# A change to a kernel

A Trainium2 kernel in Tile. Each change is traced through the code before it is run; then its result is given, and at the end why.

## The inputs

From the reference program:

~~~python
D_MODEL = 1024
BATCH = 1
SEQ = 512
DEPTH = 1
PLE_DIM = 256
EPS = 1e-6
GLA_HEADS = 4
GLA_DK = D_MODEL // 2 // GLA_HEADS
GLA_DV = D_MODEL // GLA_HEADS
GLA_RANK = 16
GLA_TAU = 16.0
GLA_CHUNK = 64
GLA_QK_W = GLA_HEADS * GLA_DK
GLA_V_W = GLA_HEADS * GLA_DV
ATT_GROUPS = ((128, 1), (512, 4), (2048, 16))
ATT_HEADS_PER_GROUP = 4
ATT_HEAD_DIM = 128
N_ATT_GROUPS = len(ATT_GROUPS)
N_ATT_HEADS = N_ATT_GROUPS * ATT_HEADS_PER_GROUP
ATT_W = ATT_HEADS_PER_GROUP * ATT_HEAD_DIM
ATT_BLOCK = 128
REL_BUCKETS = 32
REL_MAX_DIST = 2048
D_FF = 4 * D_MODEL
NEG_INF = -1e30
SPLIT_SIZES = (GLA_QK_W, GLA_QK_W, GLA_V_W, GLA_V_W, GLA_RANK,
               N_ATT_GROUPS * 3 * ATT_W, 2 * D_MODEL)
IN_COLS = sum(SPLIT_SIZES)
DEPTH_2 = 2
CHUNK = 64
A_HEADS = 4
A_WIDTH = D_MODEL
A_HEAD_DIM = A_WIDTH // A_HEADS
CONV_WIDTH = 4
B_HEADS = 8
B_WIDTH = D_MODEL
B_HEAD_DIM = B_WIDTH // B_HEADS
SB_BLOCK = 128
POOL_WINDOWS = (2, 4, 8, 16)
C_GROUPS = len(POOL_WINDOWS)
def setup_inputs(seed=0):
    out = dict(first_inputs(seed))
    for name, value in second_inputs(seed + 1).items():
        if name != "x":
            out[name + "_2"] = value
    return out
def setup_inputs(seed=0):
    import zlib
    import numpy as np
    out = dict(_drawn_inputs(seed))
    spreads = {}
    factors = {'ln1': 2.82,
     'b_a': 2.754,
     'gla_gn': 5.937,
     'ln3': 200.0,
     'post_norm_g_2': 2.889,
     'bias_i_2': 64.0,
     'head_norm_g_2': 4.201,
     'ln2': 7.067,
     'p': 3.075,
     'w_pp': 3.098,
     'w_pg': 4.45}
    for name, (base, spread) in spreads.items():
        noise = np.random.default_rng([zlib.crc32(name.encode()), seed]).standard_normal(out[name].shape)
        drawn = base * np.exp(spread * noise) if base else spread * noise
        out[name] = __import__('jax').numpy.asarray(drawn.astype(out[name].dtype))
    for name, factor in factors.items():
        out[name] = (out[name] * factor).astype(out[name].dtype)
    return out
~~~

## The kernel

This version passes the check below. Parts that the changes do not touch are left out, as marked.

~~~python
import math
from collections import deque
from contextlib import ExitStack
import numpy as np
import concourse.bass as bass
import concourse.tile as tile
from concourse import mybir
from concourse._compat import with_exitstack
F32 = mybir.dt.float32
F32R = mybir.dt.float32r
I32 = mybir.dt.int32
AF = mybir.ActivationFunctionType
ALU = mybir.AluOpType
P = 128
T = 512
D = 1024
KT = D // P
EPS = 1e-6
NEG = -1e30
EXPLN = "natural_log_exp_and_others"
A_Q, A_K, A_V, A_R, A_HA, A_ATT, A_GATE = 0, 512, 1024, 2048, 3072, 3088, 7696
B_QA, B_KA, B_VA, B_OA, B_ZA, B_IA, B_FA, B_QB, B_KB, B_VB, B_ZB = (
    0, 1024, 2048, 3072, 4096, 5120, 5124, 5128, 6152, 7176, 8200)
D_FF = 4096
C_W = 2048
POOL_WINDOWS = (2, 4, 8, 16)
VEC_SPEC = [("ln1", 8), ("ln2", 8), ("ln3", 8), ("ln_f", 8), ("pre_norm_g_2", 16),
            ("post_norm_g_2", 16), ("gla_gn", 8), ("b_a", 4), ("head_norm_g_2", 8),
            ("pool_scale_2", 16), ("conv_qk_2", 64)]
VOFF = {}
_o = 0
for _n, _w in VEC_SPEC:
    VOFF[_n] = _o
    _o += _w
NVEC = _o
WIDE = ((512, 0), (384, 128), (256, 256), (256, 256))
PLACE = ((0, 0), (1, 0), (2, 0), (2, 256))
BANKN = (512, 384, 512)
ALL = slice(0, T)
HALVES = (slice(0, T // 2), slice(T // 2, T))
SLOTS = {'e': 44, 's': 16, 'r': 16}
KIND = {"attention": "s", "gla": "r", "stick": "s", "mlstm": "r", "ml_out": "r", "ml_gates": "r"}
TAIL = 2
ROUNDS = "a0 z0 a1 a2 z1 a3 z2 z3"
BANKS = 2
NCONST = P + 64 + P
PAD = 88
AHEAD = 4
POOLSQ = 1
PIECES = slice(0, 256), slice(256, 1024)
HEAD = [("x", 0), ("w", 0), ("x", 1), ("w", 1)] + [("x", k) for k in range(2, KT)]
LAG = {'attention': (2, 5, 2), 'gla': (2, 3, 1, 2, 4), 'ml_gates': (5,), 'mlstm': (4, 0, 2), 'ml_out': (1, 0), 'stick': (0, 3, 3)}
QBANKS, PER_SLOT = 4, 2
RAW_BUFS, HL_BUFS = 3, 4
BIASW = (383, 255, 255)
N_ONEHOT = sum(BIASW)
def zs(t):
    return t.rearrange("p (i z) -> p z i", z=4)
class Net:
    def __init__(self, ctx, tc, io):
        self.tc, self.nc, self.io = tc, tc.nc, io
        self.sb = ctx.enter_context(tc.tile_pool(name="sb", bufs=1))
        self.ps = ctx.enter_context(tc.tile_pool(name="ps", bufs=1, space=bass.MemoryType.PSUM))
        self.dr = ctx.enter_context(tc.tile_pool(name="dr", bufs=1, space=bass.MemoryType.DRAM))
        self.n = 0
        self.blocks = []
        self.prog = []
        self.side = deque()
        self.jobs = deque()
        self.raw, self.hl = {}, {}
        self.nd = self.ns = 0
        self.taps = {}
        self.kind = "e"
    def _nm(self):
        self.n += 1
        return f"t{self.n}"
    def S(self, n=T, dt=F32, p=P, kind=None):
        k = kind or self.kind
        return self.sb.tile([p, n], dt, name=self._nm(), tag=k, bufs=SLOTS[k])
    def M(self, n=16, p=P):
        return self.sb.tile([p, n], F32, name=self._nm(), tag="m", bufs=24)
    def C(self, shape, dt=F32):
        nm = "c" + self._nm()
        return self.sb.tile(shape, dt, name=nm, tag=nm, bufs=1)
    def MM(self):
        return self.ps.tile([P, T], F32, name=self._nm(), tag="mm", bufs=4)
    def Q(self):
        return self.ps.tile([P, T], F32, name=self._nm(), tag="q", bufs=4)
    def tap(self, name, ap):
        if name in self.io:
            self.nc.sync.dma_start(self.io[name], ap)
    pin = False
    def pinned(self, ins):
        return self.tc.keep_in_program_order(ins) if self.pin else ins
    def act(self, out, in_, func, **kw):
        self.pinned(self.nc.scalar.activation(out, in_, func, **kw))
    def log1pexp(self, outs, ins, bias=0.0):
        last = None
        for o, x in zip(outs, ins):
            last = self.nc.scalar.activation(o, x, AF.Abs, bias=bias)
        with self.tc.issue_after(last.ins):
            last = self.nc.scalar.preload_act_table_set(EXPLN)
        with self.tc.issue_after(last.ins):
            for o in outs:
                last = self.nc.scalar.activation(o, o, AF.Exp, scale=-1.0)
        with self.tc.issue_after(last.ins):
            for o in outs:
                self.act(o, o, AF.Ln, bias=1.0)
    def tt(self, out, a, b, op):
        self.pinned(self.nc.vector.tensor_tensor(out, a, b, op=op))
    def mul(self, out, a, b):
        self.tt(out, a, b, ALU.mult)
    def add(self, out, a, b):
        self.tt(out, a, b, ALU.add)
    def sub(self, out, a, b):
        self.tt(out, a, b, ALU.subtract)
    def stt(self, out, a, s, b, op0=ALU.mult, op1=ALU.mult):
        self.pinned(self.nc.vector.scalar_tensor_tensor(out, a, s, b, op0=op0, op1=op1))
    def ts(self, out, a, s1, op0, s2=None, op1=None):
        if op1 is None:
            self.nc.vector.tensor_scalar(out, a, s1, None, op0=op0)
        else:
            self.nc.vector.tensor_scalar(out, a, s1, s2, op0=op0, op1=op1)
    def mm(self, out, lhsT, rhs, start, stop):
        self.nc.tensor.matmul(out, lhsT, rhs, start=start, stop=stop, skip_group_check=True)
    def vec(self, name, j):
        o = VOFF[name] + j
        return self.vecs[:, o:o + 1]
    def split(self, x, kind=None):
        h, l = (self.S(dt=F32R, p=x.shape[0], kind=kind) for _ in range(2))
        self.act(h, x, AF.Copy)
        self.sub(l, x, h.bitcast(F32))
        return h, l
    def split_n(self, x, n):
        h = self.S(dt=F32R)
        l = self.S(dt=F32R) if 2 * n > T else h[:, n:]
        self.act(h[:, 0:n], x[:, 0:n], AF.Copy)
        self.sub(l[:, 0:n], x[:, 0:n], h[:, 0:n].bitcast(F32))
        return h[:, 0:n], l[:, 0:n]
    def cols(self, pair, lo, n):
        return pair[0][:, lo:lo + n], pair[1][:, lo:lo + n]
    def at(self, tiles, j):
        b, lo = PLACE[j]
        return tiles[b][:, lo:lo + WIDE[j][0]]
    def at2(self, pairs, j):
        b, lo = PLACE[j]
        return self.cols(pairs[b], lo, WIDE[j][0])
    def causal(self, t, j, op):
        base = WIDE[j][1] - j * P
        n = P - base
        self.nc.gpsimd.affine_select(t[:, 0:n], t[:, 0:n], pattern=[[1, n]], compare_op=op, fill=0.0,
                                     base=base, channel_multiplier=-1)
    def split_scaled(self, x, g, pair=None, sl=ALL):
        h, l = pair or (self.S(dt=F32R), self.S(dt=F32R))
        self.act(h[:, sl], x[:, sl], AF.Copy, scale=g)
        self.stt(l[:, sl], x[:, sl], g, h[:, sl].bitcast(F32), ALU.mult, ALU.subtract)
        return h, l
    def load_chunk(self, j):
        while self.nd <= min(j, len(self.units) - 1):
            t = self.sb.tile([P, 1024], F32, name=self._nm(), tag="raw", bufs=RAW_BUFS)
            self.nc.sync.dma_start(t, self.io["wstream"][self.nd])
            self.raw[self.nd] = t
            self.nd += 1
    def split_chunk(self, j):
        while self.ns <= min(j, len(self.units) - 1):
            self.load_chunk(self.ns)
            raw = self.raw.pop(self.ns)
            h = self.sb.tile([P, 1024], F32R, name=self._nm(), tag="wh", bufs=HL_BUFS)
            l = self.sb.tile([P, 1024], F32R, name=self._nm(), tag="wl", bufs=HL_BUFS)
            self.act(h, raw, AF.Copy)
            self.sub(l, raw, h.bitcast(F32))
            self.hl[self.ns] = (h, l)
            self.ns += 1
            self.load_chunk(self.ns - 1 + RAW_BUFS)
    def load(self, dst, src):
        self.tc.keep_in_program_order(self.nc.sync.dma_start(dst, src))
    def unit(self, blocks, emit, evac=None, pre=None, byhalf=False):
        return {"blocks": blocks, "emit": emit, "evac": evac, "pre": pre, "byhalf": byhalf}
    def group(self, *units, joint=8, halves=False):
        self.prog.append(("units", units, (joint, halves)))
    def go(self, gen):
        self.prog.append(("go", gen, None))
    def wait(self):
        self.prog.append(("wait", None, None))
    def do(self, fn):
        self.prog.append(("do", fn, None))
    def use(self, n, slots):
        self.held.append([self.slot + slots, n])
    def take(self, n):
        e = [1 << 30, n]
        self.held.append(e)
        return e
    def give(self, e, slots):
        e[0] = self.slot + slots
    def step(self, e):
        self.kind = KIND[e["gen"].__name__]
        try:
            y = next(e["gen"])
        except StopIteration:
            self.side.remove(e)
            return
        finally:
            self.kind = "e"
        e["at"], e["need"] = self.slot + y[0], y[1]
        e["if"] = y[2] if len(y) > 2 else None
    def pump(self):
        self.slot += 1
        done = 0
        for e in list(self.side):
            busy = sum(n for t, n in self.held if t > self.slot)
            if e["at"] <= self.slot and busy + e["need"] <= QBANKS and (e["if"] is None or e["if"]()):
                self.step(e)
                done += 1
                if done == PER_SLOT:
                    break
        self.held = [h for h in self.held if h[0] > self.slot]
    def run(self):
        self.units = [u for kind, us, _ in self.prog if kind == "units" for u in us]
        self.slot, self.held, self.side = 0, [], []
        i = 0
        for kind, x, how in self.prog:
            if kind == "go":
                e = {"gen": x}
                self.side.append(e)
                self.step(e)
            elif kind == "wait":
                while self.side:
                    self.pump()
            elif kind == "do":
                x()
            else:
                m = len(x)
                self.split_chunk(i + HL_BUFS - 1)
                for _ in range(m):
                    self.pump()
                    if self.jobs:
                        self.jobs.popleft()()
                joint, halves = how
                hl = [self.hl.pop(i + q) for q in range(m)]
                for sl in HALVES if halves else (ALL,):
                    lists = [u["emit"](*hl[q], *((sl,) if halves else ())) for q, u in enumerate(x)]
                    for k in range(max(len(l) for l in lists)):
                        for l in lists[:joint]:
                            if k < len(l):
                                for f in l[k]:
                                    f()
                    for l in lists[joint:]:
                        for fs in l:
                            for f in fs:
                                f()
                    for u in x:
                        if u["byhalf"] and u["evac"]:
                            u["evac"](sl)
                for u in x:
                    if u["pre"]:
                        u["pre"]()
                for u in x:
                    if not u["byhalf"] and u["evac"]:
                        u["evac"]()
                i += m
    def fm(self, wname, lead, col, xs, evac, k0=0, hold=None, first=True, last=True, pre=None, byhalf=False):
        st = hold if hold is not None else {}
        def emit(h, l, sl=ALL):
            fresh = first and (sl.start == 0 or byhalf > 1)
            if fresh:
                st["ps"] = self.MM()
            ps = st["ps"][:, sl]
            out = []
            for k in range(8):
                xh, xl = (t[:, sl] for t in xs[k0 + k])
                wh, wl = h[:, k * P:(k + 1) * P], l[:, k * P:(k + 1) * P]
                s, e = fresh and k == 0, last and k == 7
                out.append([
                    lambda ps=ps, a=wh, b=xh, s=s: self.mm(ps, a, b, s, False),
                    lambda ps=ps, a=wh, b=xl: self.mm(ps, a, b, False, False),
                    lambda ps=ps, a=wl, b=xh, e=e: self.mm(ps, a, b, False, e)])
            return out
        ev = (lambda *sl: evac(st["ps"], *sl)) if last else None
        blocks = [(wname, lead, (k0 + k) * P, col, P) for k in range(8)]
        return self.unit(blocks, emit, ev, pre, byhalf)
    def narrow(self, name, xs, evac, pre=None, bank=None):
        st = {}
        def emit(h, l, sl=ALL):
            if sl.start == 0:
                st["ps"] = (bank or self.MM)()
                hv, lv = (t.rearrange("p (k c) -> p k c", c=P)[:, :, 64:] for t in (h, l))
                self.nc.gpsimd.tensor_copy(hv, lv)
            ps = st["ps"][:, sl]
            out = []
            for k in range(8):
                xh, xl = (t[:, sl] for t in xs[k])
                w, s = h[:, k * P:(k + 1) * P], k == 0 and sl.start == 0
                out.append([
                    lambda a=w, b=xh, s=s: self.mm(ps, a, b, s, False),
                    lambda a=w, b=xl, e=k == 7: self.mm(ps, a, b, False, e)])
            return out
        def both(out, r):
            n = out.shape[0]
            t = self.S(p=n)
            self.mul(out, st["ps"][0:n, :], r[0:n, :])
            self.mul(t, st["ps"][64:64 + n, :], r[64:64 + n, :])
            self.add(out, out, t)
        return self.unit([(name, 0, k * P, 0, P) for k in range(8)], emit, lambda: evac(both), pre)
    def fm_multi(self, wname, lead, col, nt, nk, xs, evac, k0=0, bank=None):
        st = {}
        def emit(h, l):
            st["ps"] = [(bank or self.MM)() for _ in range(nt)]
            out = []
            for n in range(nt):
                ps = st["ps"][n]
                for k in range(nk):
                    o = (n * nk + k) * P
                    xh, xl = xs[k0 + k]
                    wh, wl = h[:, o:o + P], l[:, o:o + P]
                    s, e = k == 0, k == nk - 1
                    out.append([
                        lambda ps=ps, a=wh, b=xh, s=s: self.mm(ps, a, b, s, False),
                        lambda ps=ps, a=wh, b=xl: self.mm(ps, a, b, False, False),
                        lambda ps=ps, a=wl, b=xh, e=e: self.mm(ps, a, b, False, e)])
            return out
        def ev():
            for n in range(nt):
                evac(n, st["ps"][n])
        blocks = [(wname, lead, (k0 + k) * P, col + n * P, P) for n in range(nt) for k in range(nk)]
        return self.unit(blocks, emit, ev)
    def tok(self, pieces, xs, z, evac, nk=8):
        st, fs = {}, {}
        parts = nk // 2
        def sel(x, j):
            if z:
                return x.rearrange("p (i z) -> p z i", z=4)[:, j]
            return x[:, j * P:(j + 1) * P]
        def mk(part):
            def emit(h, l):
                if part == 0:
                    st["ps"] = [self.MM() for _ in range(4)]
                for k in range(2):
                    xh, xl = xs[part * 2 + k]
                    w = slice(k * T, (k + 1) * T)
                    for j in range(4):
                        s = part == 0 and k == 0
                        e = part == parts - 1 and k == 1
                        fs[part, k, j] = lambda o=st["ps"][j], a=(sel(xh, j), sel(xl, j)), b=(h[:, w], l[:, w]), s=s, e=e: (
                            self.mm3(o, a, b, s, e))
                if part < parts - TAIL:
                    return [[fs[part, k, j] for j in range(4)] for k in range(2)]
                if part < parts - 1:
                    return [[]]
                return [[fs[p, k, j] for p in range(parts - TAIL, parts) for k in range(2)]
                        + [lambda j=j: evac(j, st["ps"][j])] for j in range(4)]
            return emit
        us = []
        for part in range(parts):
            b = [(name, lead, (part * 2 + k) * P, col, n) for k in range(2) for name, lead, col, n in pieces]
            us.append(self.unit(b, mk(part)))
        for u in us[:parts - TAIL]:
            self.group(u)
        self.group(*us[parts - TAIL:])
    def mm3(self, out, a, b, start, stop):
        (ah, al), (bh, bl) = a, b
        self.mm(out, ah, bh, start, False)
        self.mm(out, ah, bl, False, stop and al is None)
        if al is not None:
            self.mm(out, al, bh, False, stop)
    def rnorm(self, pair, n):
        ps = self.Q()
        self.mm3(ps, (self.onesr, None), pair, True, True)
        r = self.S()
        self.rsq(r, ps, n)
        return r
    def sums(self, ps, col, accs, js=range(4), first=True):
        for j in js:
            for i, a in enumerate(accs):
                self.mm(ps[:, col + j:col + j + 1], a[:, j * P:(j + 1) * P], self.ones[:, 0:1],
                        first and j == js[0] and i == 0, i == len(accs) - 1)
    def rsq(self, out, in_, n):
        self.act(out, in_, AF.Sqrt, scale=1.0 / n, bias=self.eps)
        self.nc.vector.reciprocal(out, out)
    def rtoken(self, accs, n, out, js=range(4)):
        ps = self.Q()
        self.sums(ps, 0, accs, js)
        c = slice(js[0], js[-1] + 1)
        self.rsq(out[:, c], ps[:, c], n)
    def rspread(self, r, js=range(4)):
        ps = self.Q()
        for j in js:
            self.mm(ps[:, j * P:(j + 1) * P], r[:, j:j + 1].broadcast_to((P, P)), self.ident, j == js[0], True)
        return ps
    def spread(self, r):
        t = self.S()
        self.act(t, self.rspread(r), AF.Copy)
        return t
    def accum(self, st, key, sq, last):
        if key not in st:
            st[key] = sq
        elif last:
            self.add(st[key], st[key], sq)
        else:
            self.nc.gpsimd.tensor_tensor(st[key], st[key], sq, op=ALU.add)
    def silu_psum(self, ps, r):
        z = self.S()
        self.mul(z, ps, r)
        self.act(z, z, AF.Silu)
        return z
    def setup(self):
        nc, io = self.nc, self.io
        self.eps = self.C([P, 1])
        nc.vector.memset(self.eps, EPS)
        self.M(1)
        self.C([P, PAD])
        for k in "esr":
            self.S(kind=k)
        for t, n in (("raw", RAW_BUFS), ("wh", HL_BUFS), ("wl", HL_BUFS)):
            self.sb.tile([P, 1024], F32 if t == "raw" else F32R, name=self._nm(), tag=t, bufs=n)
        self.act(self.M(1), self.eps, AF.Square)
        self.vecs = self.C([P, NVEC])
        nc.sync.dma_start(self.vecs, io["vecs"])
        self.xt = [self.S() for _ in range(KT)]
        for j in range(2):
            self.raw[j] = self.sb.tile([P, 1024], F32, name=self._nm(), tag="raw", bufs=RAW_BUFS)
            self.hl[j] = tuple(self.sb.tile([P, 1024], F32R, name=self._nm(), tag=t, bufs=HL_BUFS)
                               for t in ("wh", "wl"))
        self.nd = self.ns = 2
        for what, k in HEAD:
            if what == "x":
                nc.sync.dma_start(self.xt[k], io["xT"][k * P:(k + 1) * P, :])
            else:
                for j in range(2):
                    nc.sync.dma_start(self.raw[j][:, PIECES[k]], io["wstream"][j][:, PIECES[k]])
        self.load_chunk(AHEAD)
        consts = self.C([P, NCONST])
        nc.sync.dma_start(consts, io["consts"])
        self.ident = consts[:, 0:P]
        self.icnt = consts[:, P:P + 64]
        self.cmask = consts[:, P + 64:].bitcast(I32)
        self.ones = self.C([P, P])
        self.onesr = self.C([P, P], F32R)
        self.smask = self.C([P, T])
        nc.vector.memset(self.ones, 1.0)
        nc.vector.tensor_copy(self.onesr, self.ones)
        nc.vector.memset(self.smask, 1.0)
        nc.vector.memset(self.smask.rearrange("p (c k) -> p c k", k=P)[:, :, 0:1], 0.0)
    def layer_a(self):
        nc = self.nc
        self.xs = [None] * KT
        st = {}
        def prologue():
            self.setup()
            self.pin = True
            for what, k in HEAD:
                if what == "x":
                    self.xs[k] = self.split_scaled(self.xt[k], self.vec("ln1", k))
                else:
                    for j in range(2):
                        h, l = (t[:, PIECES[k]] for t in self.hl[j])
                        r = self.raw[j][:, PIECES[k]]
                        self.act(h, r, AF.Copy)
                        self.sub(l, r, h.bitcast(F32))
            self.split_chunk(2)
            self.pin = False
            for k in range(KT):
                sq = self.S()
                if k < POOLSQ:
                    nc.gpsimd.tensor_tensor(sq, self.xt[k], self.xt[k], op=ALU.mult)
                else:
                    self.act(sq, self.xt[k], AF.Square)
                self.accum(st, "acc", sq, k >= POOLSQ)
            self.xt = None
        self.do(prologue)
        def norm1():
            acc = st["acc"]
            ps = self.Q()
            self.sums(ps, 0, (acc,))
            av = acc.rearrange("p (i z) -> p z i", z=4)
            for j in range(4):
                self.mm(ps[:, 4 + j:5 + j], av[:, j], self.ones[:, 0:1], False, True)
            self.rtok = self.M(8)
            self.rsq(self.rtok, ps[:, 0:8], D)
            self.r1 = self.spread(self.rtok)
        xs = self.xs
        AT = [{"q": [None] * 3, "k": [None] * 3} for _ in range(4)]
        VT = [None] * 3
        def qk_unit(h, g, which, pre=None):
            col = A_ATT + g * 1536 + (0 if which == "q" else 512) + h * P
            def evac(ps):
                t = self.S()
                o, ps, r = (t, ps, self.r1) if g == 0 else (
                    t.rearrange("p (z i) -> p z i", z=4), zs(ps), zs(self.r1))
                if which == "q":
                    self.stt(o, ps, P ** -0.5, r)
                else:
                    self.mul(o, ps, r)
                AT[h][which][g] = t
            return self.fm("w_in", 0, col, xs, evac, pre=pre)
        def v_units(g):
            VT[g] = [None] * 4
            def evac(j, ps):
                VT[g][j] = self.S()
                o = 4 if g else 0
                self.act(VT[g][j], ps, AF.Copy, scale=self.rtok[:, o + j:o + j + 1])
            self.tok([("w_in", 0, A_ATT + g * 1536 + 1024, T)], xs, g > 0, evac)
        def qk_head(h, pre=None):
            self.group(qk_unit(h, 0, "q", pre), qk_unit(h, 0, "k"), qk_unit(h, 1, "q"), joint=2)
            self.group(qk_unit(h, 1, "k"))
            for w in "qk":
                self.group(qk_unit(h, 2, w))
        def qk_head1(h):
            for g in range(3):
                for w in "qk":
                    self.group(qk_unit(h, g, w))
        self.oatt = [None] * 4
        qk_head(0, norm1)
        self.do(self.bias_tables)
        for g in range(3):
            v_units(g)
        self.go(self.attention(0, AT, VT))
        qk_head1(1)
        self.go(self.attention(1, AT, VT))
        qk_head1(2)
        self.go(self.attention(2, AT, VT))
        qk_head1(3)
        self.go(self.attention(3, AT, VT))
        G = {"v": [[None, None] for _ in range(4)], "q": [None] * 4, "k": [None] * 4,
             "sr": [None] * 8}
        def ha_evac(both):
            t = self.S(p=16)
            both(t, self.r1)
            G["ha"], G["wa2"] = self.split(t), self.split(self.wa2)
        self.group(self.narrow("ha", xs, ha_evac))
        for c in range(2):
            def evac(j, ps, c=c):
                G["v"][j][c] = self.S()
                self.act(G["v"][j][c], ps, AF.Copy, scale=self.rtok[:, j:j + 1])
            self.tok([("w_in", 0, A_V + c * T, T)], xs, False, evac)
        self.og = [None] * 8
        for h in range(4):
            for nm, base in (("q", A_Q), ("k", A_K)):
                def evac(ps, nm=nm, h=h):
                    t = self.S()
                    self.mul(t, ps, self.r1)
                    G[nm][h] = t
                self.group(self.fm("w_in", 0, base + h * P, xs, evac))
            for d in range(2):
                def evac(ps, n=2 * h + d):
                    G["sr"][n] = self.silu_psum(ps, self.r1)
# ... lines 546 to 548 left out
        def gate(which, n):
            def evac(ps):
                t = self.S()
                self.mul(t, ps, self.r1)
                self.act(t, t, AF.Sigmoid)
                sg[which, n] = t
            self.group(self.fm("w_in", 0, A_GATE + which * D + n * P, xs, evac))
        mix = [None] * 8
        part = {}
        def yg(n):
            def evac(ps):
                t = sg[0, n]
                self.mul(t, ps, t)
                part[n] = t
            self.group(self.fm("w_o_gla", 0, n * P, self.og, evac))
        def ya(n0):
            def evac(i, ps):
                t = sg[1, n0 + i]
                self.mul(t, ps, t)
                self.add(t, t, part[n0 + i])
                mix[n0 + i] = self.split(t)
            self.group(self.fm_multi("w_o_attn", 0, n0 * P, 2, 4, self.oatt, evac))
# ... lines 571 to 582 left out
        X = [None] * 8
        def reload():
            for k in range(KT):
                X[k] = self.S()
                self.load(X[k], self.io["xT"][k * P:(k + 1) * P, :])
        self.do(reload)
        st2 = {}
        xs2 = [None] * 8
        for n in range(8):
            def evac(ps, n=n):
                self.add(X[n], ps, X[n])
                sq = self.S()
                self.act(sq, X[n], AF.Square)
                xs2[n] = self.split_scaled(X[n], self.vec("ln2", n))
                self.accum(st2, "acc", sq, n == 7)
            self.group(self.fm("w_out", 0, n * P, mix, evac))
        def norm2():
            ps = self.Q()
            self.mm3(ps, (self.onesr, None), self.split(st2["acc"]), True, True)
            self.rr2 = self.S()
            self.ts(self.rr2, ps, 1.0 / D, ALU.mult, EPS, ALU.add)
            nc.vector.reciprocal(self.rr2, self.rr2)
        st3 = {}
        xs3 = [None] * 8
        PX = []
        def load_p():
            for k in range(2):
                t = self.S()
                self.load(t, self.io["pT"][k * P:(k + 1) * P, :])
                PX.append(self.split(t))
            tri = self.S(2 * P)
            self.load(tri, self.io["tri"])
            self.trir = self.C([P, 2 * P], F32R)
            nc.gpsimd.tensor_copy(self.trir, tri)
        for half in range(2):
            if half:
# ... lines 619 to 621 left out
            for n in range(16):
                def evac(ps, n=n, h1=h1):
                    t = self.S()
                    self.act(t, ps, AF.Relu)
                    sq = self.S()
                    self.stt(sq, ps, 0.0, t, ALU.max, ALU.mult)
                    h, l = (self.S(dt=F32R, kind="rs"[n % 2]) for _ in range(2))
                    self.act(h, t, AF.Square)
                    self.sub(l, sq, h.bitcast(F32))
                    h1[n] = (h, l)
                u = self.fm("w_mlp1", 0, (half * 16 + n) * P, xs2, evac,
# ... lines 633 to 640 left out
                def evac(ps, n=n, half=half):
                    t = self.S()
                    self.mul(t, ps, self.rr2)
                    self.add(X[n], X[n], t)
                    if half:
                        sq = self.S()
                        self.act(sq, X[n], AF.Square)
                        xs3[n] = self.split_scaled(X[n], self.vec("ln3", n))
                        self.accum(st3, "acc", sq, n == 7)
# ... lines 650 to 655 left out
        def embed(c):
            def evac(i, ps):
                t = self.S()
                self.act(t, ps, AF.Copy)
                pp[c * 4 + i] = t
            self.group(self.fm_multi("w_pp", 0, c * T, 4, 2, PX, evac, bank=self.Q))
        def norm3():
            r = self.M(4)
            self.rtoken((st3["acc"],), D, r)
            self.r3 = self.spread(r)
            self.gb = self.M(8)
            self.mul(self.gb, self.vecs[:, VOFF["ln_f"]:VOFF["ln_f"] + 8],
                     self.vecs[:, VOFF["pre_norm_g_2"]:VOFF["pre_norm_g_2"] + 8])
# ... lines 669 to 672 left out
        for n in range(8):
            def evac(ps, sl=ALL, n=n):
# ... lines 675 to 682 left out
                self.act(s1, X[n][:, sl], AF.Square)
                self.act(s2, X[n][:, sl], AF.Square, scale=self.vec("ln_f", n))
                if n < 7:
                    self.accum(self.stf, "f", s1, n == 6)
# ... lines 687 to 699 left out
    def bias_tables(self):
# ... lines 701 to 704 left out
        self.bif = self.C([36, 1])
        nc.gpsimd.memset(self.rb, NEG)
        io = self.io
        for dst, src in ((self.oh[1], io["onehot"][:, 0:T]), (self.oh[0], io["onehot"][:, T:N_ONEHOT]),
                         (self.rb[0:32, :], io["rel_bias"]), (self.wa2, io["w_a2"]), (self.bif[0:4, :], io["b_i"]),
                         (self.bif[32:36, :], io["b_f"])):
            self.load(dst, src)
        self.bdram = self.dr.tile([12, 1024], F32, name="bdram", tag="bdram")
        oh = [(0, self.oh[1], T), (T, self.oh[0], N_ONEHOT - T)]
        for o, t, n in oh:
            ps = self.Q()
            self.mm(ps[0:12, 0:n], self.rb, t, True, True)
            sb = self.S(p=12)
            nc.vector.tensor_copy(sb[:, 0:n], ps[0:12, 0:n])
            nc.sync.dma_start(self.bdram[:, o:o + n], sb[:, 0:n])
        self.skew, o = [], 0
        for g, w in enumerate(BIASW):
            t = self.dr.tile([4, P * w], F32, name=f"skew{g}", tag=f"skew{g}")
            nc.sync.dma_start(t.rearrange("h (p w) -> h p w", w=w),
                                self.bdram[4 * g:4 * g + 4, None, o:o + w].broadcast_to((4, P, w)))
            self.skew.append(t)
            o += w
    def toeplitz(self, dst, g, h, n):
        w = BIASW[g]
        base = self.skew[g][h:h + 1, 127:128]
        src = bass.AP(tensor=base.tensor, offset=base.offset, ap=[[w - 1, P], [1, n]])
        self.nc.sync.dma_start(dst, src)
    def attention(self, h, AT, VT):
        nc = self.nc
# ... lines 734 to 741 left out
        L = []
        def reduce(ps, lo, n, bias, col, dst):
            nc.vector.tensor_tensor_reduce(dst[:, lo:lo + n], ps[:, lo:lo + n], bias, scale=1.0, scalar=-3e38,
                                           op0=ALU.add, op1=ALU.max, accum_out=mx[:, col:col + 1])
        for b in range(2):
# ... lines 747 to 782 left out
        self.tt(ov[:, 0, 4:8], mx[:, 4:8], mx[:, 8:12], ALU.max)
        self.sub(e[:, 0:4], mx[:, 4:8], ov[:, 0, 4:8])
        self.sub(e[:, 4:8], mx[:, 8:12], ov[:, 0, 4:8])
        self.act(e, e, AF.Exp)
        t8 = self.M(8)
        self.mul(t8, e, s[:, 4:12])
        self.add(ov[:, 1, 4:8], t8[:, 0:4], t8[:, 4:8])
        dn = self.dr.tile([2, T], F32, name=self._nm(), tag="dn", bufs=2)
        dc = self.dr.tile([2, T], F32, name=self._nm(), tag="dc", bufs=2)
        oth = self.M(16)
        tv = oth.rearrange("p (c j) -> p c j", c=2)
        for c in range(2):
            nc.sync.dma_start(dn[c].rearrange("(n p) -> p n", p=P), ov[:, c, 0:4])
            nc.sync.dma_start(dc[c].rearrange("(p z) -> p z", z=4), ov[:, c, 4:8])
        for c in range(2):
            nc.sync.dma_start(tv[:, c, 0:4], dc[c].rearrange("(n p) -> p n", p=P))
            nc.sync.dma_start(tv[:, c, 4:8], dn[c].rearrange("(p z) -> p z", z=4))
        m8, ab, w = self.M(8), self.M(16), self.M(8)
        self.tt(m8, own[:, 0:8], oth[:, 0:8], ALU.max)
        self.sub(ab[:, 0:8], own[:, 0:8], m8)
        self.sub(ab[:, 8:16], oth[:, 0:8], m8)
        self.act(ab, ab, AF.Exp)
        self.mul(w, ab[:, 0:8], own[:, 8:16])
# ... lines 806 to 817 left out
        PT = []
        for t in range(4):
# ... lines 820 to 823 left out
            d = self.S()
            self.act(d[:, lo * P:], ps[:, lo * P:], AF.Copy)
            PT.append(d)
        yield LAG["attention"][2], 2
        self.use(2, 1)
        def vt(g, j):
            return VT[g][j][:, h * P:(h + 1) * P]
# ... lines 831 to 842 left out
        t0 = self.S()
        self.act(t0, o0, AF.Copy)
        self.add(t0.rearrange("p (i z) -> p z i", z=4), t0.rearrange("p (i z) -> p z i", z=4),
                 o12.rearrange("p (z i) -> p z i", z=4))
        self.tap(f"oatt{h}", t0)
        self.oatt[h] = self.split(t0)
    def gla(self, h, G):
# ... lines 850 to 852 left out
        ps = self.Q()
# ... lines 854 to 857 left out
        self.ts(b, ps, ba, ALU.add, 0.0, ALU.min)
        self.sub(b, b, a)
        nc.vector.tensor_tensor_scan(a, self.smask, b, 0.0, ALU.mult, ALU.add)
        a3 = a.rearrange("p (c k) -> p c k", k=P)
        ko, c = self.S(), self.S()
        self.sub(ko.rearrange("p (c k) -> p c k", k=P), a3[:, :, P - 1:P].broadcast_to((P, 4, P)), a3)
        self.sub(c.rearrange("p (c k) -> p c k", k=P), a3, a3[:, :, 63:64].broadcast_to((P, 4, P)))
        qd, ki = self.S(), b
        self.act(a, a, AF.Exp, scale=1.0 / 16.0)
        self.act(qd, c, AF.Exp, scale=1.0 / 16.0)
        self.act(ki, c, AF.Exp, scale=-1.0 / 16.0)
        self.act(ko, ko, AF.Exp, scale=1.0 / 16.0)
        q, k = G["q"][h], G["k"][h]
        qp = c
# ... lines 872 to 877 left out
        ps = self.Q()
        for p in range(4):
            self.mm(ps[:, p * P:(p + 1) * P], ki[:, p * P:(p + 1) * P], qd[:, p * P:(p + 1) * P], p == 0, True)
        if h < 2:
            G["at", h] = self.S()
            nc.gpsimd.memset(G["at", h], 0.0)
        at = G["at", h % 2]
        nc.vector.copy_predicated(at.rearrange("p (a b) -> p a b", b=P),
                                  self.cmask[:, None, :].broadcast_to((P, 4, P)),
                                  ps.rearrange("p (a b) -> p a b", b=P))
        ps = self.Q()
        for p in range(3):
            nc.tensor.transpose(ps[:, p * P:(p + 1) * P], ko[:, p * P:(p + 1) * P], self.ident)
        kt = self.S()
        self.act(kt[:, 0:3 * P], ps[:, 0:3 * P], AF.Copy)
        yield LAG["gla"][2], 2
        self.use(2, 1)
        v = [G["v"][j][h // 2][:, (h % 2) * 256:(h % 2) * 256 + 256] for j in range(4)]
        ST = [None]
# ... lines 897 to 911 left out
        for d in range(2):
# ... lines 913 to 919 left out
            o, s = self.S(), self.S()
            self.act(o, ps, AF.Copy)
            self.act(s, ps, AF.Square)
            os_.append(o)
# ... lines 924 to 935 left out
    def layer_b(self):
        nc = self.nc
        X, xs, stf = self.X, self.xsB, self.stf
        def normb():
# ... lines 940 to 951 left out
            self.xdram = self.dr.tile([D, T], F32, name="xdram", tag="xdram")
            for n in range(8):
                nc.sync.dma_start(self.xdram[n * P:(n + 1) * P, :], X[n])
                X[n] = None
        W = "w_in_ab_2"
        GT = {}
        def gates_evac(both):
            t, zf = self.S(p=36), self.S(p=4)
            both(t, self.rb_)
            self.ts(zf, t[32:36, :], self.bif[32:36, :], ALU.add)
            self.ts(t[0:4, :], t[0:4, :], self.bif[0:4, :], ALU.add)
            GT["i"], GT["f"] = t[0:4, :], zf
        gu = self.narrow("gates", xs, gates_evac, pre=normb, bank=self.Q)
        VA = [[None] * 4 for _ in range(4)]
        VB = [[None] * 4 for _ in range(4)]
        def v_units(c):
            def evac(j, ps):
                r = self.rtok[:, j:j + 1]
                h, l = self.S(dt=F32R), self.S(dt=F32R)
                self.act(h, ps, AF.Copy, scale=r)
                self.stt(l, ps, r, h.bitcast(F32), ALU.mult, ALU.subtract)
                VA[j][c], VB[j][c] = self.cols((h, l), 0, 256), self.cols((h, l), 256, 256)
            self.tok([(W, 0, B_VA + c * 256, 256), (W, 0, B_VB + c * 256, 256)], xs, False, evac)
        ML = [{"q": [None] * 2, "k": [None] * 2, "so": [None] * 2, "sz": [None] * 2} for _ in range(4)]
        SB = [{} for _ in range(8)]
        self.ya = [None] * 16
        def conv_unit(h, d, which):
            base = B_QA if which == "q" else B_KA
            n = 2 * h + d + (0 if which == "q" else 8)
            def evac(ps):
                x, y = self.S(), self.S()
                self.mul(x, ps, self.rb_)
                self.act(y, x, AF.Copy, scale=self.vec("conv_qk_2", n * 4 + 3))
                for s in (1, 2, 3):
                    self.stt(y[:, s:], x[:, :T - s], self.vec("conv_qk_2", n * 4 + 3 - s), y[:, s:],
                             ALU.mult, ALU.add)
                self.act(y, y, AF.Silu)
                ML[h][which][d] = y
            return self.fm(W, 0, base + (2 * h + d) * P, xs, evac)
        def qk_ml(h):
            us = [conv_unit(h, d, w) for d in range(2) for w in "qk"]
            if h == 0:
                self.group(us[0], gu, halves=True)
                self.acol = None
                self.go(self.ml_gates(GT))
                us = us[1:]
            for u in us:
                self.group(u)
# ... lines 1000 to 1002 left out
                def ev_o(ps, d=d):
                    t = self.S()
                    self.mul(t, ps, self.rb_)
                    self.act(t, t, AF.Sigmoid)
                    ML[h]["so"][d] = t
                def ev_z(ps, d=d):
                    ML[h]["sz"][d] = self.silu_psum(ps, self.rb_)
# ... lines 1010 to 1014 left out
        def qk_sb(h):
            def ev_q(ps):
                t = self.S()
                self.stt(t, ps, P ** -0.5, self.rb_)
                SB[h]["q"] = t
            def ev_k(ps):
                t = self.S()
                self.mul(t, ps, self.rb_)
                SB[h]["k"] = t
            self.group(self.fm(W, 0, B_QB + h * P, xs, ev_q))
            self.group(self.fm(W, 0, B_KB + h * P, xs, ev_k))
        def z_sb(h):
            def ev(ps):
                SB[h]["sz"] = self.silu_psum(ps, self.rb_)
                self.sb_out(h, SB)
            self.group(self.fm(W, 0, B_ZB + h * P, xs, ev))
        def rnd_a(i):
            qk_ml(i)
            v_units(i)
            self.go(self.mlstm(i, ML, VA))
            qk_sb(2 * i)
            self.go(self.stick(2 * i, SB, VB))
            qk_sb(2 * i + 1)
            self.go(self.stick(2 * i + 1, SB, VB))
        def rnd_z(i):
            oz_ml(i)
            self.go(self.ml_out(i, ML))
            for h in (2 * i, 2 * i + 1):
                z_sb(h)
# ... lines 1044 to 1046 left out
        def unspill():
            for n in range(8):
                X[n] = self.S(kind="r")
                self.load(X[n], self.xdram[n * P:(n + 1) * P, :])
                self.stt(X[n], X[n], self.vec("ln_f", n), self.r3f)
# ... lines 1052 to 1054 left out
        for n in range(8):
            hold = {}
            def evac(ps, sl=ALL, n=n):
                if sl.start == 0:
                    self.Y[n], self.stp[n] = self.S(kind="s"), self.S()
                self.act(self.stp[n][:, sl], ps[:, sl], AF.Square)
                self.act(self.Y[n][:, sl], ps[:, sl], AF.Copy, scale=self.vec("post_norm_g_2", n))
                if n < 7:
                    self.accum(self.stp, "p", self.stp[n], n == 6)
                else:
                    self.start_c(sl)
# ... lines 1066 to 1072 left out
    def ml_gates(self, GT):
# ... lines 1074 to 1077 left out
        self.ts(zf, zf, 0.0, ALU.min)
        self.sub(zf, zf, t)
        onesrow = self.S(p=4)
        nc.gpsimd.memset(onesrow, 1.0)
        nc.vector.tensor_tensor_scan(b, onesrow, zf, 0.0, ALU.mult, ALU.add)
        self.sub(gi, gi, b)
        nc.vector.tensor_tensor_scan(u, onesrow, gi, 0.0, ALU.mult, ALU.max)
        self.add(b, b, u)
        self.act(b, b, AF.Exp, scale=-1.0)
        self.udram = self.dr.tile([8, T], F32, name="udram", tag="udram")
        nc.sync.dma_start(self.udram[0:4, :], u)
        nc.sync.dma_start(self.udram[4:8, :], b)
        yield LAG["ml_gates"][0], 1
        self.use(1, 1)
        ps = self.Q()
# ... lines 1093 to 1096 left out
    def mlstm(self, h, ML, VA):
# ... lines 1098 to 1101 left out
        for t, r in ((ub, h), (em, 4 + h)):
            nc.sync.dma_start(t, self.udram[r:r + 1, :].broadcast_to((P, T)))
        W = [self.S() for _ in BANKN]
        for b, n in enumerate(BANKN):
            for j in range(4):
                if PLACE[j][0] == b:
                    w = self.at(W, j)
                    self.ts(w, ub[:, WIDE[j][1]:], self.acol[:, 4 * j + h:4 * j + h + 1], ALU.subtract, 0.0, ALU.max)
            self.act(W[b][:, 0:n], W[b][:, 0:n], AF.Exp, scale=-1.0)
            for j in range(4):
                if PLACE[j][0] == b:
# ... lines 1113 to 1168 left out
    def stick(self, h, SB, VB):
# ... lines 1170 to 1172 left out
        held = self.take(3)
# ... lines 1174 to 1185 left out
        after = [self.split_n(a[1], BANKN[1]), self.split_n(a[2], 256), self.at2(sp, 3)]
# ... lines 1187 to 1198 left out
        A = [self.split_n(a[b], n) for b, n in enumerate(BANKN)]
        yield LAG["stick"][2], 1
        self.use(1, 1)
        ps = self.Q()
        for j in range(4):
            self.mm3(ps[:, WIDE[j][1]:], self.cols(VB[j][h // 2], (h % 2) * P, P), self.at2(A, j), j == 0, j == 3)
        o = self.S()
        self.act(o, ps, AF.Copy)
        self.tap(f"sb{h}", o)
        SB[h]["o"] = o
        self.sb_out(h, SB)
    def sb_out(self, h, SB):
        if "o" in SB[h] and "sz" in SB[h]:
            o = SB[h]["o"]
            self.mul(o, o, SB[h]["sz"])
            self.ya[8 + h] = self.split(o, "e")
    def layer_c(self):
        nc = self.nc
        X, Y = self.X, self.Y
# ... lines 1218 to 1237 left out
        def normc():
            r4 = self.M(4)
            self.rtoken((st["c"],), D, r4)
            self.rc = self.spread(r4)
            self.transpose_x()
        W = "w_in_c_2"
# ... lines 1244 to 1246 left out
        def p_unit(n, pre=None):
            g = n // 4
            w = POOL_WINDOWS[g]
            def evac(ps):
# ... lines 1251 to 1260 left out
                self.mul(s[:, 0:w - 1], s[:, 0:w - 1], self.icnt[:, 0:w - 1])
                self.sub(o[:, 0:w - 1], s[:, 0:w - 1], p[:, 0:w - 1])
                self.tap(f"pool{n}", o)
                pooled[n] = self.split(o)
            return self.fm(W, 0, n * P, xs, evac, pre=pre)
        def z_unit(n):
            def evac(ps):
                sz[n] = self.silu_psum(ps, self.rc)
            return self.fm(W, 0, C_W + n * P, xs, evac)
        def lazy(g):
            class L:
                def __getitem__(s, k):
                    return pooled[g * 4 + k]
            return L()
        def pw(g):
            for c in range(2):
                def evac(i, ps, c=c):
                    n = g * 4 + c * 2 + i
                    t = sz[n]
                    self.stt(t, ps, self.vec("pool_scale_2", n), t)
                    mixed[n] = self.split(t, "rs"[n % 2])
                self.group(self.fm_multi("pool_w_2", g, c * 256, 2, 4, lazy(g), evac))
# ... lines 1283 to 1293 left out
        def load_g():
            self.pgb = [self.S(), self.S()]
            for i in range(2):
                self.load(self.pgb[i], self.io["pg1"][0:1, i * T:(i + 1) * T].broadcast_to((P, T)))
            for j in range(4):
                ss[j] = self.M(2)
        self.do(load_g)
        def out_rows(j):
            r = self.M(1)
            self.act(r, ss[j][:, 1:2], AF.Sqrt, scale=1.0 / D, bias=ss[j][:, 0:1])
            nc.vector.reciprocal(r, r)
            for i in range(2):
                y = Yt[j][i]
                self.stt(y, y, r, self.xt5[j][i], ALU.mult, ALU.add)
                (nc.sync if i else nc.scalar).dma_start(
                    self.io["out"][j * P:(j + 1) * P, i * T:(i + 1) * T], y)
        for c in range(2):
            def evac(j, ps, c=c):
                Yt[j][c] = self.S()
                sq = self.S()
                last = nc.scalar.activation(sq, ps, AF.Square, accum_out=ss[j][:, c:c + 1])
                self.mul(Yt[j][c], ps, self.pgb[c])
                if c == 0:
                    self.ts(ss[j][:, 0:1], ss[j][:, 0:1], 1.0 / D, ALU.mult, EPS, ALU.add)
                    if j == 3:
                        with self.tc.issue_after(last.ins):
                            nc.scalar.preload_act_table_set("sqrt_and_others")
                else:
                    out_rows(j)
            self.tok([("w_out_c_2", 0, c * T, T)], mixed, False, evac, nk=16)
    def transpose_x(self):
        X = self.X
        self.xt5 = [[None, None] for _ in range(4)]
        for j in range(4):
            for i in range(2):
                def job(j=j, i=i):
                    ps = self.Q()
                    for n in range(4):
                        self.nc.tensor.transpose(ps[:, n * P:(n + 1) * P],
                                                 X[4 * i + n][:, j * P:(j + 1) * P], self.ident)
                    t = self.S()
                    self.act(t, ps, AF.Copy)
                    self.xt5[j][i] = t
                self.jobs.append(job)
@with_exitstack
def build(ctx: ExitStack, tc: tile.TileContext, io):
    net = Net(ctx, tc, io)
    net.layer_a()
    net.layer_b()
    net.layer_c()
    net.run()
def plan():
    net = Net.__new__(Net)
    net.prog, net.nc, net.n = [], None, 0
    net.layer_a()
    net.layer_b()
    net.layer_c()
    return [u["blocks"] for kind, us, _ in net.prog if kind == "units" for u in us]
def _bucket(n):
    nf = np.maximum(n, 1).astype(np.float32)
    large = 16 + (np.log(nf / 16) / np.log(2048 / 16) * 16).astype(np.int32)
    return np.where(n < 16, n, np.minimum(large, 31)).astype(np.int32)
def constants():
# ... lines 1357 to 1369 left out
    icnt = np.tile((1.0 / np.arange(1, 65)).astype(f), (P, 1))
    return {"consts": np.concatenate([np.eye(P, dtype=f), icnt, cm], axis=1), "onehot": oh, "tri": tri}
def layout(inputs):
# ... lines 1373 to 1389 left out
    for name, n in VEC_SPEC:
        if name == "conv_qk_2":
            vs.append(a[name].reshape(4, 16, P).transpose(2, 1, 0).reshape(P, 64))
        else:
            vs.append(a[name].reshape(n, P).T)
    m = {"wstream": ws, "vecs": np.concatenate(vs, axis=1), "xT": a["x"][0].T, "pT": a["p"][0, 0].T,
         "rel_bias": a["rel_bias"], "w_a2": a["w_a2"][0],
         "pg1": a["post_norm_g_2"][1:2],
# ... lines 1398 to 1400 left out
def kernel(**inputs):
    import concourse.bacc as bacc
    from concourse.bass_utils import run_bass_kernel_spmd
    arrays = layout(inputs)
    nc = bacc.Bacc("TRN2", target_bir_lowering=False, num_devices=1)
    io = {k: nc.dram_tensor(k, v.shape, mybir.dt.from_np(v.dtype), kind="ExternalInput").ap()
          for k, v in arrays.items()}
    io["out"] = nc.dram_tensor("out", (T, D), F32, kind="ExternalOutput").ap()
    with tile.TileContext(nc) as tc:
        build(tc, io)
    r = run_bass_kernel_spmd(nc, [arrays], core_ids=[0])
    return r.results[0]["out"][None]
~~~

## The check

Each version is built for the chip and then run in the instruction-level simulator with its race detector on. The run must end, and the outputs must be finite and agree with the reference within bounds. A version can fail by a data race, a semaphore race, a deadlock, NaN or inf, wrong values, a read of memory that it has not written, or a refusal by the build. The simulator fills memory that was never written with NaN and refuses most reads of bytes that still belong to an earlier tile. Tile gives a tile its slot at its first write; tiles of one tag take their slots in the order in which the code first writes them, while other ready work may be reordered; a deadlock over slots is found when the kernel is built. The race detector takes semaphore waits and drains, with what follows from them, as order. Queue order serves between TensorE's matmuls and transposes, except in the row-tile case below; on another engine it does not order a compute instruction's write after an earlier compute instruction's read, whatever the distance. It also counts as data races, when nothing orders them, two engines on one PSUM bank and 32-partition quadrant, reads included; two matmuls from different row tiles of one tiling mode into one bank and quadrant; and two Pool instructions in which different Q7 cores both read or both write the same 16 partitions, the cores being counted from each operand's start partition. A wait on an engine's compute instruction covers its earlier compute instructions. Most reads of SBUF or PSUM bytes last written under another tensor's name are refused, padding included.

## Change 1, to the kernel above

~~~diff
--- before.py
+++ after.py
@@ -38,7 +38,7 @@
 BANKN = (512, 384, 512)
 ALL = slice(0, T)
 HALVES = (slice(0, T // 2), slice(T // 2, T))
-SLOTS = {'e': 44, 's': 16, 'r': 16}
+SLOTS = {'e': 30, 's': 16, 'r': 16}
 KIND = {"attention": "s", "gla": "r", "stick": "s", "mlstm": "r", "ml_out": "r", "ml_gates": "r"}
 TAIL = 2
 ROUNDS = "a0 z0 a1 a2 z1 a3 z2 z3"
@@ -51,7 +51,7 @@
 HEAD = [("x", 0), ("w", 0), ("x", 1), ("w", 1)] + [("x", k) for k in range(2, KT)]
 LAG = {'attention': (2, 5, 2), 'gla': (2, 3, 1, 2, 4), 'ml_gates': (5,), 'mlstm': (4, 0, 2), 'ml_out': (1, 0), 'stick': (0, 3, 3)}
 QBANKS, PER_SLOT = 4, 2
-RAW_BUFS, HL_BUFS = 3, 4
+RAW_BUFS, HL_BUFS, LEAD = 2, 8, 1
 BIASW = (383, 255, 255)
 N_ONEHOT = sum(BIASW)
 def zs(t):
@@ -157,21 +157,18 @@
         return h, l
     def load_chunk(self, j):
         while self.nd <= min(j, len(self.units) - 1):
-            t = self.sb.tile([P, 1024], F32, name=self._nm(), tag="raw", bufs=RAW_BUFS)
-            self.nc.sync.dma_start(t, self.io["wstream"][self.nd])
-            self.raw[self.nd] = t
+            h, l = (self.sb.tile([P, 1024], F32R, name=self._nm(), tag=t, bufs=HL_BUFS) for t in ("wh", "wl"))
+            self.nc.gpsimd.dma_start(h, self.io["wstream"][self.nd])
+            self.hl[self.nd] = h, l
             self.nd += 1
     def split_chunk(self, j):
         while self.ns <= min(j, len(self.units) - 1):
             self.load_chunk(self.ns)
-            raw = self.raw.pop(self.ns)
-            h = self.sb.tile([P, 1024], F32R, name=self._nm(), tag="wh", bufs=HL_BUFS)
-            l = self.sb.tile([P, 1024], F32R, name=self._nm(), tag="wl", bufs=HL_BUFS)
-            self.act(h, raw, AF.Copy)
-            self.sub(l, raw, h.bitcast(F32))
-            self.hl[self.ns] = (h, l)
+            h, l = self.hl[self.ns]
+            self.act(l, h.bitcast(F32), AF.Copy, scale=-1.0)
+            self.nc.gpsimd.dma_start(l, self.io["wstream"][self.ns], accum_op=ALU.add)
             self.ns += 1
-            self.load_chunk(self.ns - 1 + RAW_BUFS)
+            self.load_chunk(self.ns - 1 + LEAD)
     def load(self, dst, src):
         self.tc.keep_in_program_order(self.nc.sync.dma_start(dst, src))
     def unit(self, blocks, emit, evac=None, pre=None, byhalf=False):
@@ -230,7 +227,8 @@
                 x()
             else:
                 m = len(x)
-                self.split_chunk(i + HL_BUFS - 1)
+                self.split_chunk(i + HL_BUFS - 2)
+                self.load_chunk(i + HL_BUFS - 1)
                 for _ in range(m):
                     self.pump()
                     if self.jobs:
@@ -427,7 +425,6 @@
             else:
                 for j in range(2):
                     nc.sync.dma_start(self.raw[j][:, PIECES[k]], io["wstream"][j][:, PIECES[k]])
-        self.load_chunk(AHEAD)
         consts = self.C([P, NCONST])
         nc.sync.dma_start(consts, io["consts"])
         self.ident = consts[:, 0:P]
~~~

### Trace

1. The hunks in order.
 - `SLOTS['e']` goes from 44 to 30; tag `e` holds [128, 512] 4-byte tiles, 2 KiB per partition.
 - `RAW_BUFS` 3→2, `HL_BUFS` 4→8, new `LEAD = 1`; tags `raw`, `wh`, `wl` hold 4 KiB tiles.
 - `load_chunk` now allocates the `wh`/`wl` pair and loads `h` (F32R) from `wstream` with a GpSimd DMA.
 - `split_chunk` writes `l = -h` on ScalarE, then adds `wstream` into `l` with an accumulating GpSimd DMA.
 - `run` splits to `i + 6` and loads to `i + 7`.
 - `setup` loses `self.load_chunk(AHEAD)`.

2. Does the space still fit? Tag `e` gives back 14 × 2 = 28 KiB and `raw` gives back 4 KiB. `wh` and `wl` take 2 × 4 × 4 = 32 KiB. The net is 0 bytes, so no refusal for space.

3. Are the new DMAs legal? `wstream` is F32 and `h` is F32R. The Trainium skill (DMA: Bandwidth & Descriptors) says a float32r destination always casts, and that cast and accumulate belong to the GpSimd queue. Both transfers are on `nc.gpsimd`, with SBUF as destination. The engine is right.

4. Is the accumulate ordered after its base? The same page warns that an accumulate reads its destination and writes it later. `self.act(l, h.bitcast(F32), AF.Copy, scale=-1.0)` writes `l` under the name the DMA then updates, and Tile orders that write-after-write with a semaphore. The matmuls read `l` after the DMA through the tracked dependency. Value: `-h + w`, the same residue as `raw - h`. Nothing is read before it is written.

5. Chunk indices. `setup` makes chunks 0 and 1 by hand with `raw` (2 tiles, 2 buffers) and sets `nd = ns = 2`. In the prologue `split_chunk(2)` calls `load_chunk(2)`, splits chunk 2, sets `ns = 3` and loads chunk 3. At the first group, i = 0: chunks split to 6, loaded to 7. That makes 8 live pairs, 0 to 7, in 8 buffers. At a middle i, chunks i to i+7 are 8 again, and chunk i−1 has its readers already in the code. At the end, `min(j, len(self.units) - 1)` stops both loops. `hl.pop(i + q)` with m up to 3 finds split chunks. The removed `load_chunk(AHEAD)` only loaded chunks early, and `load_chunk(self.ns)` covers them.

6. Do 30 slots of tag `e` suffice in layer A? In the prologue `self.kind` is "e", so `xt` takes 8 and `split_scaled` takes two `self.S(dt=F32R)` per k, 16 for `xs`. That is 24, plus the squares: `acc` and one more at a time. It fits, and `xt` is free afterwards.

7. Next, `norm1` and head 0. `self.r1 = self.spread(...)` is 1 slot; `acc` is released. `qk_unit`'s `evac` does `t = self.S()` with kind "e" (`step` restores "e" in `finally`), so head 0 takes 6: 16 + 1 + 6 = 23. `bias_tables` has short-lived `sb` tiles. Then `VT[g][j] = self.S()` runs 12 times: 35 asked for, against 30.

8. Can the eighth `VT` tile get its slot? `AT[0]` is read by `attention(0)`, later in the code, but its own tiles have kind "s", so its score work may be reordered ahead of the blocked `VT` copies and release head 0's q and k tiles. This place alone is not a proven cycle.

9. Then head 1. What cannot leave by now: `xs` 16, whose later readers include the `A_GATE` units; `r1` 1, read by every later `evac`; `VT` 12, which `vt(g, j)` reads in each of the four heads, the last time in `attention(3)`. The sum is 29. One slot remains for `AT[1]["q"][0]`. `AT[1]["k"][0]` comes next in the code and needs a 31st tile. A score product takes q and k together, so q waits for k's tile and k waits for q's slot. `VT` cannot go until `attention(3)`, which needs `AT[3]`, later in the tag's order. The score lines of `attention` are left out, so whether q is first copied elsewhere is not visible.

10. An independent count in layer B. `ROUNDS` is "a0 z0 a1 a2 z1 a3 z2 z3". At a3 the rounds z0 and z1 have made `self.ya[8 + h] = self.split(o, "e")` for h = 0 to 3: 8 `e` tiles, kept for the output product. `xs` is `self.xsB`, 8 pairs by its use in `fm`; its allocation is in lines left out. If those are `e` tiles, 16 more stay until the z units of round z3. `v_units(3)` writes `h, l` for j = 0 to 3, 8 tiles, shared by `mlstm(3)`, `stick(6)` and `stick(7)`. They stay until `stick(7)`, whose q and k are written after them. 16 + 8 + 8 = 32, already over 30 without `rb_`. The later q and k cannot come first, since the tag's first writes follow code order. This is a second cycle, conditional only on the unseen tag.

11. Could the old 44 have carried the same load? Layer A: 29 + 6 = 35 fits in 44; the 32 counted in layer B are below 44 too. So the passing version agrees with these counts, and only the new 30 falls below them.

12. Forecast. The DMA split, the chunk indices and the space sum close. The cut of tag `e` to 30 slots does not: 29 tiles are pinned through the attention heads, and a q/k pair needs two more, with a further overfull point in layer B. No schedule can free a slot there, because every holder's last reader lies behind the blocked write. The build should find a deadlock over slots, before any simulation of values.

Verdict before the run: it deadlocks (chance of passing: 6 in 100).

### Result

The version deadlocked.

~~~text
DeadlockException: Deadlock detected!
Tile t178_986 (needed by I-987, InstTensorTensor from kernel.py::110) is waiting for a slot of tag 'e' of pool 'sb' (bufs=30); all of that tag's slots are held by t111_517, t112_531, t113_545, t114_559, t127_645, t128_659, t129_673, t130_687, t143_773, t144_787, t145_801, t146_815, t153_856, t30_112, t31_113, t32_120, t33_121, t34_128, t35_129, t36_132, t37_133, t38_136, t39_137, t40_140, t41_141, t42_144, t43_145, t44_148, t45_149, t71_290.
Tile t193_1089 (needed by I-1090, InstMatmult from kernel.py::125) is waiting for a slot of tag 'mm' of pool 'ps' (bufs=4); all of that tag's slots are held by t177_961, t181_993, t185_1025, t189_1057.
Tile t196_1122 (needed by I-1124, InstDMACopy from kernel.py::161) is waiting for a slot of tag 'wh' of pool 'sb' (bufs=8); all of that tag's slots are held by t141_758, t148_823, t150_828, t154_860, t179_990, t183_1022, t187_1054, t191_1086.
If the tiles on a line above must be live at the same time, raise bufs= for their tag or give some of them another tag.
  line 1406, in kernel: with tile.TileContext(nc) as tc:
~~~

## Trying a fix

Step 9 found it. Of tag `e`'s 30 slots, t30 to t45 are `xs` (16), t71 is `r1`, t111 to t146 the 12 `VT` tiles, t153 head 1's q. t178, written by `mul`, is its k. The `mm` and `wh` lines follow; `SLOTS['e']` must return to 44.

~~~diff
--- before.py
+++ after.py
@@ -39,5 +39,5 @@
 ALL = slice(0, T)
 HALVES = (slice(0, T // 2), slice(T // 2, T))
-SLOTS = {'e': 30, 's': 16, 'r': 16}
+SLOTS = {'e': 44, 's': 16, 'r': 16}
 KIND = {"attention": "s", "gla": "r", "stick": "s", "mlstm": "r", "ml_out": "r", "ml_gates": "r"}
 TAIL = 2
@@ -52,5 +52,5 @@
 LAG = {'attention': (2, 5, 2), 'gla': (2, 3, 1, 2, 4), 'ml_gates': (5,), 'mlstm': (4, 0, 2), 'ml_out': (1, 0), 'stick': (0, 3, 3)}
 QBANKS, PER_SLOT = 4, 2
-RAW_BUFS, HL_BUFS, LEAD = 2, 8, 1
+HL_BUFS, LEAD = 5, 1
 BIASW = (383, 255, 255)
 N_ONEHOT = sum(BIASW)
@@ -409,6 +409,6 @@
         for k in "esr":
             self.S(kind=k)
-        for t, n in (("raw", RAW_BUFS), ("wh", HL_BUFS), ("wl", HL_BUFS)):
-            self.sb.tile([P, 1024], F32 if t == "raw" else F32R, name=self._nm(), tag=t, bufs=n)
+        for t, n in (("wh", HL_BUFS), ("wl", HL_BUFS)):
+            self.sb.tile([P, 1024], F32R, name=self._nm(), tag=t, bufs=n)
         self.act(self.M(1), self.eps, AF.Square)
         self.vecs = self.C([P, NVEC])
@@ -416,5 +416,5 @@
         self.xt = [self.S() for _ in range(KT)]
         for j in range(2):
-            self.raw[j] = self.sb.tile([P, 1024], F32, name=self._nm(), tag="raw", bufs=RAW_BUFS)
+            self.raw[j] = self.sb.tile([P, 1024], F32, name=self._nm(), tag="wl", bufs=HL_BUFS)
             self.hl[j] = tuple(self.sb.tile([P, 1024], F32R, name=self._nm(), tag=t, bufs=HL_BUFS)
                                for t in ("wh", "wl"))
~~~

Tag `e` regains its proven 44 slots. The large tags take 88 + 64 + 40 = 192 KiB, against 196 before the change. The two startup tiles share `wl`: with `l` of chunks 0 to 2 that makes five, and they are released before chunk 3. Splitting to i + 3 still covers groups of four. The remaining risk is what the deadlock hid: the casting load and the accumulate into F32R, in legality or in rounding. Chance of passing: 77 in 100.

The patched version passed the check.

The run confirms that 44 slots suffice, that the casting load and the accumulate are accepted and stay within bounds, and that `wl` can hold the startup tiles; it was not run on a chip. The patch cures the fault and keeps the DMA split, but gives up three of the eight weight pairs. "must return to 44" is too strong: no printed line requires that exact number, and step 11 counts less. The sharing of `wl` was not tested alone.

## Why change 1 failed

The rule that decides the case comes from the check's statement: tiles of one tag take their slots in the order in which the code first writes them, and a shortage that no release can end is found at the build. The count of live tiles comes from the code. Before the change tag `e` had 44 slots, above the 31 that the code needs at this point.

On a chip. The build stops while the instructions are being ordered, so no program exists and nothing reaches a chip.

The trace in hindsight. Step 9 decided it, with 29 pinned tiles and a q/k pair that needs two more.

One false phrase in step 9: `r1` "read by every later `evac`". The later `tok` evacuation for `G["v"]` reads `self.rtok`, and `yg` and `ya` read neither. `r1` stays pinned all the same, through units such as `gate`.

Step 8's doubt is settled: all 12 `VT` tiles got slots and head 0's q and k were gone. Step 9's doubt about a q copy is settled too, if t153_856 is that q.

Step 10 rests on the unprinted allocation of `xsB`, and the build stopped before it could be tested with 30 slots; in the patched version layer B fits in 44.

To carry over. When a change cuts the slots of a tag to pay for other buffers, add up, at each first write of that tag, the tiles whose last reader lies behind it and cannot be reordered ahead of it, and compare the sum, plus one for the tile being written, with the new count.
